# A change to a kernel

A Trainium2 kernel in raw Bass. Each change is traced through the code before it is run; then its result is given, and at the end why.

## The inputs

From the reference program:

~~~python
D_MODEL = 1024
BATCH = 1
SEQ = 512
DEPTH = 2
N_META = 16
MLA_HEADS = 8
Q_LORA = 384
KV_LORA = 256
QK_NOPE = 64
QK_ROPE = 32
V_HEAD = 64
ROPE_THETA = 10000.0
Q_BLOCK = 128
HG_HEADS = 4
HG_KDIM = 128
HG_VDIM = 128
HG_CHUNK = 64
D_FF = 2816
EPS = 1e-6
NEG_BIG = -1e30
F_MIN = 1e-20
MLA_WIDTH = MLA_HEADS * V_HEAD
HG_FWIDTH = HG_HEADS * HG_KDIM
HG_WIDTH = HG_HEADS * HG_VDIM
IN_SPLITS = (Q_LORA, KV_LORA, QK_ROPE, HG_FWIDTH, HG_FWIDTH, HG_WIDTH, HG_WIDTH, D_MODEL, D_MODEL)
D_IN = sum(IN_SPLITS)
DEPTH_2 = 1
SSM_WIDTH = D_MODEL // 2
SSM_GROUP = 16
SSM_GROUPS = SSM_WIDTH // SSM_GROUP
SSM_STATE = 64
N_HEADS = 8
HEAD_DIM = 64
ATTN_WIDTH = N_HEADS * HEAD_DIM
KV_DIM = HEAD_DIM
IDX_HEADS = 4
IDX_DIM = 64
INDEX_TOPK = 256
N_BRANCH = 2
D_FF_2 = -(-8 * D_MODEL // (3 * 256)) * 256
RMS_EPS = 1e-6
DT_MIN = 1e-3
DT_MAX = 1e-1
IN_SIZES = (SSM_WIDTH, ATTN_WIDTH, KV_DIM, KV_DIM, IDX_HEADS * IDX_DIM, IDX_DIM, IDX_HEADS, N_BRANCH * D_MODEL)
def setup_inputs(seed=0):
    out = dict(first_inputs(seed))
    for name, value in second_inputs(seed + 1).items():
        if name != "x":
            out[name + "_2"] = value
    return out
def setup_inputs(seed=0):
    import zlib
    import numpy as np
    out = dict(_drawn_inputs(seed))
    spreads = {}
    factors = {'ffn1_norm': 3.308,
     'mix_norm': 3.058,
     'q_norm': 8.0,
     'kv_norm': 8.0,
     'hg_lb_raw': 2.827,
     'hg_norm': 4.759,
     'ffn2_norm': 3.972,
     'norm1_g_2': 4.723,
     'A_re_2': 64.0,
     'A_im_2': 36.392,
     'log_dt_2': 36.976,
     'B_re_2': 51.296,
     'B_im_2': 51.168,
     'C_re_2': 51.352,
     'C_im_2': 51.816,
     'b_glu_2': 44.317,
     'q_norm_g_2': 8.0,
     'k_norm_g_2': 8.0,
     'idx_k_norm_g_2': 7.672,
     'norm2_g_2': 3.569}
    for name, (base, spread) in spreads.items():
        noise = np.random.default_rng([zlib.crc32(name.encode()), seed]).standard_normal(out[name].shape)
        drawn = base * np.exp(spread * noise) if base else spread * noise
        out[name] = __import__('jax').numpy.asarray(drawn.astype(out[name].dtype))
    for name, factor in factors.items():
        out[name] = (out[name] * factor).astype(out[name].dtype)
    return out
~~~

## The kernel

This version passes the check below. Parts that the changes do not touch are left out, as marked.

~~~python
from contextlib import ExitStack
import itertools
import numpy as np
import concourse.bass as bass
from concourse import mybir
F32 = mybir.dt.float32
F32R = mybir.dt.float32r
I32 = mybir.dt.int32
ALU = mybir.AluOpType
ACT = mybir.ActivationFunctionType
AX = mybir.AxisListType.X
P = 128
D = 1024
KD = D // P
N_META, SEQ = 16, 512
T1 = N_META + SEQ
DEPTH = 2
# ... lines 18 to 38 left out
U_HG = U_UKV + 8
U_GATE = U_HG + 16
U_PROJ = U_GATE + 16
# ... lines 42 to 44 left out
assert LAYER % 4 == 0
# ... lines 46 to 55 left out
assert len(KT1) == LAYER
# ... lines 57 to 59 left out
TT1 = [(0, 16)] + [(16 + 128 * i, 128) for i in range(4)]
# ... lines 61 to 88 left out
def build(nc, a, out):
    with ExitStack() as ctx:
# ... lines 91 to 114 left out
        rstd = at("rstd", [P, T1])
# ... lines 116 to 156 left out
        gate_stored = [ctx.enter_context(nc.semaphore(f"gate_stored{i}")) for i in range(2)]
        S = {n: ctx.enter_context(nc.semaphore(n)) for n in ("apart warm s5v_in gate_sig gates_in split_hi split_done gemm_done evacuated norm_act x_ready ss_done rms_done rstd_ok "
                  "w_prod w_own w_p1 w_read w_free w_gate w_sum w_hi w_lo w_x w_t w_thi w_tlo silu_done a_done ahi_done a_ready sig_done m_done mhi_done m_ready consts_in params_in "
# ... lines 160 to 167 left out
        gscr = nc.dram_tensor("gate_scratch", [2 * KD, P, T1], F32, kind="Internal").ap()
# ... lines 169 to 236 left out
        gates1 = gat[:, :].rearrange("p (m t) -> p m t", t=T1)
        gates2 = gat[:, 0:2 * KD * SEQ].rearrange("p (m t) -> p m t", t=SEQ)
        hgv = [gst[:, 0, :], gst[:, 1, :], negt[:, 0:T1], negt[:, T1:2 * T1]]
        HK4 = 512
        ORDINARY = 2
# ... lines 242 to 251 left out
        class Plan:
            def __init__(self, steps, slices, units):
                self.slices, self.units = slices, units
                self.tiles = [(k, kt, kk) for k, kt in units for kk in range(kt)]
                self.parts, self.done, at = [], [], 0
                for n in range(steps):
                    self.parts.append([])
                    self.done.append([])
                    for x in slices(n):
                        self.parts[-1].append(self.tiles[at:at + x])
                        self.done[-1].append([units.index((k, kt)) for k, kt, kk in self.tiles[at:at + x] if kk == kt - 1])
                        at += x
                assert at == len(self.tiles), (at, len(self.tiles))
            def ends(self, n, slot):
                return self.done[n][slot]
        class PlanHG(Plan):
# ... lines 268 to 276 stand in the diff
        KI, VW, K2, U0, Q0 = 2, 3, 4, 5, 9
        EARLY = 2
        LATE = EARLY + 7
        MORE2 = [(U_GATE2 + g, KD) for g in range(LATE, 16)] + [(U_GLU + j, 4) for j in range(4)] + [(U_PROJ2 + m, 4) for m in range(KD - 2)]
        GELU_AT, GLU_AT, HT_AT = 9, 13, 20
        def slices2(n):
            if n == 0:
                return 8, 3
            if n < 8:
                return 2, 2
            if n < 10:
                return 2, 1
            if n == 10:
                return 6, 3
            if n == 11:
                return 2, 1
# ... lines 293 to 300 left out
        class Attn:
            def __init__(self, tt, name, sets, first=0):
                self.tt, self.first, self.groups = tt, first, len(tt) - first
                self.n = self.groups * HEADS
                self.sets = sets
# ... lines 306 to 314 left out
            def score(self, n):
                return self.sets[n % 2]
            def turned(self, n, x, rows, sz):
                return bank[2][0:rows, x * 128:x * 128 + sz] if x < 4 else self.score(n)[0:rows, 1, 384:384 + sz]
        at1 = [Attn(TT1, f"mla{l}", (aux45, pair[1]), int(l == DEPTH - 1)) for l in range(DEPTH)]
# ... lines 320 to 323 left out
        def mask1(i, c0, c1):
            st, sz = TT1[i]
# ... lines 326 to 332 left out
        def _(sp):
# ... lines 334 to 343 left out
            def ffn(l, ub, gate, up, down, up0, hold=False, fs=None):
                f0, k = 0, ub
                for nf in SEGS:
                    first = ORDINARY if f0 == 0 and fs is not None else 0
                    for j in range(2 * first):
                        load(l, k + 2 * j, cols(gate, l, 0, KD, (f0 + j) * P), KD)
# ... lines 350 to 352 left out
                    with sp.Fori(0, nf // 2 - first) as i:
                        for j in range(2):
                            f, kj = f0 + 2 * first + j, k + 4 * first + 2 * j
                            pair_ = [cols(gate, l, 0, KD, f * P + i * (2 * P)), cols(up, l, 0, KD, up0 + f * P + i * (2 * P))]
# ... lines 357 to 370 left out
            for l in range(DEPTH):
# ... lines 372 to 383 left out
                tiles(l, U_GATE, a["w_in"], 2 * KD, KD, h0 + 2048)
# ... lines 385 to 397 left out
        def _(pool):
            pool.sem_inc(S["gemm_done"], SPL)
            pool.sem_inc(S["evacuated"], PAIRS)
# ... lines 401 to 444 left out
            for l in range(DEPTH):
# ... lines 446 to 452 left out
                run(l, U_GATE, [KD] * 4, 4, 2)
# ... lines 454 to 503 left out
            assert tabs[0] == 8
# ... lines 505 to 511 left out
        def _(pe):
            def gemm(l, k, kt, xs, th, i=0, ready=None, t0=0, sums=None, part=None, alone=False):
# ... lines 514 to 521 left out
                def term(kk, n):
# ... lines 523 to 526 left out
                    if 2 * th == SEQ:
                        return nc.tensor.matmul(pp[:, 0, :], wk, x[:, kk, t0:t0 + SEQ], start=first, stop=last)
                    for h in range(2):
                        mm = nc.tensor.matmul(pp[:, h, 0:th], wk, x[:, kk, t0 + h * th:t0 + (h + 1) * th], start=first, stop=last)
# ... lines 531 to 562 left out
            def winograd(l, k, n, i, fs, th):
# ... lines 564 to 578 left out
                up, gate = (wh[:, s, :], wl[:, s, :]), (wh[:, s1, :], wl[:, s1, :])
# ... lines 580 to 582 left out
                pe.wait_ge(S["w_tlo"], 4 * fs + 4)
# ... lines 584 to 592 left out
                product(1, weights(*gate, HK4), combined(3), lo=(S["split_done"], U(l, k + 1, i) + 1)).then_inc(S["gemm_done"], 1)
# ... lines 594 to 628 left out
            def proj(l, ub, y, th, yr, t0=0):
                with pe.Fori(0, KD // 4) as i:
                    for j in range(4):
                        gemm(l, ub + j, 4, y, th, i, ready=(lambda kk: (S["yo_ready"], yr + kk + 1)) if j == 0 else None, t0=t0)
            def wo(l, ub, th, m0):
                for part in (range(KD - 1), (KD - 1,)):
                    for j in range(2):
                        for kk in part:
                            if j == 0:
                                pe.wait_ge(S["m_ready"], m0 + kk + 1)
# ... lines 639 to 641 left out
            def attention(A, lhs_q, rhs_k, v_of, mask_of, between=None, after=None, tail=None):
                tt, sm = A.tt, A.sem
                ctr = {"r": 0}
                def scores(n):
                    i, h = A.at(n)
                    st, sz = tt[i]
                    K = st + sz
# ... lines 649 to 657 left out
                    for b, c0, c1 in parts:
                        mm = nc.tensor.matmul(b[0:sz, 0:c1 - c0], lhs_q(h, st, sz), rhs_k(h, c0, c1), start=True, stop=mask_of(i, c0, c1)[2] is None)
                        m0, m1, msk = mask_of(i, c0, c1)
                        if msk is not None:
                            mm = nc.tensor.matmul(b[0:sz, m0:m1], identr[:, :] if sz == P else ident[0:sz, 0:sz], msk, start=False, stop=True)
# ... lines 663 to 718 left out
            def v_turns(src, base, tiles=range(len(TT1)), free=None):
                for i in tiles:
                    st, sz = TT1[i]
# ... lines 722 to 729 left out
            for l in range(DEPTH):
# ... lines 731 to 742 left out
                def rotate(u, pa=aux45, src=SG):
                    pe.wait_ge(S["evacuated"], U(l, u) + 1 + PAIRS)
                    for h in range(2):
                        mm = nc.tensor.matmul(pa[:, h, 0:th], rotm, tm(src)[:, h * th:(h + 1) * th], start=True, stop=True)
                    mm.then_inc(S["rot_done"], 1)
                rotate(U_C + 5)
                gemm(l, U_UQ + 4, KQ, (ah, al), th)
                gemm(l, U_UQ + 5, KQ, (ah, al), th)
                for j in range(8):
                    if j == 1:
                        rotate(U_UQ + 4, aux45, GS)
                    if j == 2:
                        rotate(U_UQ + 5, aux67, SG)
                    gemm(l, U_UKV + j, KKV, (ah[:, KQ:KQ + KKV, :], al[:, KQ:KQ + KKV, :]), th,
                         ready=(lambda kk: (S["x_ready"], xb + KD + KQ + kk + 1)) if j == 0 else None)
# ... lines 758 to 764 stand in the diff
                            if kk < 2:
                                continue
                            if kk in (4, 6):
                                v_tiles(kk // 2)
                        gemm(l, k, kt, (xh, xl), th, part=(kk,), alone=True)
                        if n == slot == 0 and kk == KD - 1:
                            v_tiles(4)
                            pe.wait_ge(S["vt_copied"], l * 10 + 4)
                t0, T = real(l)
                def first_gate(x):
                    if x == 0:
                        pe.wait_ge(S["evacuated"], U(l, U_GATE) + PAIRS)
                        gemm(l, U_GATE, KD, (xh, xl), T // 2, t0=t0)
                pe.wait_ge(S["evacuated"], U(l, U_HG) + PAIRS)
                for kk in range(2):
# ... lines 780 to 786 left out
                lv = 0
                for i, (st, sz) in enumerate(TT1):
                    nl = sz.bit_length()
                    for m in range(nl):
                        if m or i == 0:
                            pe.wait_ge(S["kd_ready"], l * LEVELS + lv + 1)
                        if lv >= 2:
                            pe.wait_ge(S["merged_lv"], l * LEVELS + lv - 1)
                        for h in range(HG):
# ... lines 796 to 799 left out
                            mm = nc.tensor.matmul(bank[lv % 2][0:sz, h * 128:h * 128 + n], lt, rt, start=True, stop=True)
                        mm.then_inc(S["lv_done"], 1)
                        if lv in GATE_AT[1:]:
                            gemm(l, U_GATE + GATE_AT.index(lv), KD, (xh, xl), T // 2, t0=t0)
                        lv += 1
                    more_tiles = i < len(TT1) - 1
# ... lines 806 to 815 left out
                    pe.wait_ge(S["merged_lv"], l * LEVELS + lv)
# ... lines 817 to 844 left out
                for x in range(KD):
                    gemm(l, U_PROJ + x, 4, (ah[:, 0:4, :], al[:, 0:4, :]), T // 2, t0=t0,
# ... lines 847 to 852 left out
                proj(l, U_PROJ + KD, (ah[:, 4:8, :], al[:, 4:8, :]), T // 2, l * 8 + 4, t0)
# ... lines 854 to 953 left out
            def more2(n, slot):
                for k, kt, kk in PLAN2.parts[n][slot]:
# ... lines 956 to 973 left out
        def _(act):
# ... lines 975 to 982 left out
            def ahead(l, k, i=0, turns=1):
                kts = KT2 if l is None else KT1 + KT1[:AHEAD]
                if k + AHEAD < len(kts):
                    first = 0 if turns > 1 else 4 * i if isinstance(i, int) else 0
                    n = {kts[k + AHEAD + first + 4 * t] for t in range(turns)}
                    assert len(n) == 1
# ... lines 989 to 992 left out
            def rms(n, T, width, dst, pa=aux45, e=0, f=1.0):
                act.wait_ge(S["ss_done"], n + 1)
                nc.scalar.activation(halves(dst[:, 0:T], T), pa[:, :, 0:T // 2], ACT.Sqrt, scale=1.0 / (width * f * f),
# ... lines 996 to 1015 left out
            def ffn(l, ub, fi, T, nrm, gain, last, hook=None, fs=None, own=None):
# ... lines 1017 to 1020 left out
                for g, nf in enumerate(SEGS):
                    def turn(i, turns, k=k, f0=f0, g=g, tile0=0, early=False):
                        if fs is not None and not early:
                            w_his(l, k + 3, wpair(fs, g, i), i)
                        for j in range(2):
                            n = fi * FT + f0 + j + i * 2
                            if j == 1 and fs is not None and not early:
                                act.wait_ge(S["w_gate"], wpair(fs, g, i) + 1)
                            else:
                                act.wait_ge(S["evacuated"], U(l, k + 2 * j, i) + 1 + PAIRS)
                            nc.scalar.activation(tm(SG, T), tm(GS, T), ACT.Silu).then_inc(S["silu_done"], 1)
                            if j == 0 and fs is not None and not early:
                                act.wait_ge(S["w_prod"], wpair(fs, g, i) * 5 + 6)
                                nc.scalar.activation(tm(SQA)[:, 0:T // 2], wbank[0][:, 0:T // 2], ACT.Copy).then_inc(S["w_p1"], 1)
                            else:
                                ahead(l, k + 2 * j, i, turns)
                            act.wait_ge(S["a_done"], n + 1)
# ... lines 1038 to 1044 stand in the diff
                    peel = nf != KD
                    early = ORDINARY if g == 0 and fs is not None else 0
                    if early:
                        for i in range(early):
                            turn(i, 1, early=True)
                        with act.Fori(0, nf // 2 - early) as i:
                            turn(i, nf // 2 - early, k + 4 * early, f0 + 2 * early, tile0=2 * early)
                    else:
                        with act.Fori(0, nf // 2 - peel) as i:
                            turn(i, nf // 2 - peel)
                    if peel:
                        turn(nf // 2 - 1, 1)
                    k += 2 * nf
                    if g == len(SEGS) - 1:
                        last(l, k, nrm, gain, T)
                    elif hook is not None:
# ... lines 1061 to 1067 left out
            def residual(l, ub, nrm, gain, T):
# ... lines 1069 to 1072 left out
                rms(nrm, T, D, rstd)
            def residual_twice(l, ub, nrm, gain, T):
# ... lines 1075 to 1082 left out
                    ahead(l, ub + m)
                act.wait_ge(S["ss_done"], nrm + 1)
                nc.scalar.activation(halves(rstd2[:, :], T), aux45[:, :, 0:T // 2], ACT.Copy, scale=EPS).then_inc(S["f_var"], 1)
                rms(nrm, T, D, rstd)
            def store(l, ub, nrm, gain, T):
                for m in range(KD):
                    ahead(l, ub + m)
                    act.wait_ge(S["evacuated"], U(l, ub + m) + 1 + PAIRS)
                    act.dma_start(out[m * P:(m + 1) * P, :], hT[:, m, N_META:T1]).then_inc(S["stored"], 16)
            def gate(l, ub, g, T, sets):
                act.wait_ge(S["evacuated"], U(l, ub + g) + 1 + PAIRS)
                if l is None:
                    ins = nc.scalar.activation(gst[:, g % 2, 0:T], gst[:, g % 2, 0:T], ACT.Tanh, scale=0.5)
                else:
                    ins = nc.scalar.activation(gst[:, g % 2, 0:T], gst[:, g % 2, 0:T], ACT.Sigmoid)
                ins.then_inc(S["gate_sig"], 1)
# ... lines 1099 to 1109 stand in the diff
                    nc.scalar.activation(mh[:, m, 0:T], tm(MB[m % 2], T), ACT.Copy).then_inc(S["mhi_done"], 1)
                    ahead(l, ub + m)
            def attention(A, between=None, scale=None):
                tt, sm = A.tt, A.sem
                for n in range(A.n):
                    i, h = A.at(n)
                    st, sz = tt[i]
                    K = st + sz
                    act.wait_ge(sm["max_done"], n + 1)
                    if n >= 2:
                        act.wait_ge(sm["pt_done"], rounds_until(A, n - 2))
                    if K > 512:
                        src, dst = A.score(n)[0:sz, :, 0:K // 2], pbuf[n % 2][0:sz, 0:K].rearrange("p (a t) -> p a t", a=2)
                    else:
                        src, dst = A.score(n)[0:sz, 0, 0:K], pbuf[n % 2][0:sz, 0:K]
                    nc.scalar.activation(dst, src, ACT.Exp, bias=nmx[0:sz, n:n + 1], scale=1.0 if scale is None else scale[0:sz, n:n + 1],
# ... lines 1126 to 1143 left out
            rms(0, T1, D, rstd)
            for l in range(DEPTH):
# ... lines 1146 to 1166 left out
                def hg_inputs(n):
                    for slot in range(2):
                        for q in PLANS[l].ends(n, slot):
                            ahead(l, U_HG + q)
                    if n == PLANS[l].silu:
                        act.wait_ge(S["evacuated"], U(l, U_HG + 8) + PAIRS)
                        for x in (HQ, HGT):
                            for j in range(4):
                                nc.scalar.activation(x[:, j, :], x[:, j, :], ACT.Silu).then_inc(S["hg_act"], 1)
                    if n == PLANS[l].sig:
                        act.wait_ge(S["evacuated"], U(l, U_HG + 12) + PAIRS)
                        for j in range(4):
                            nc.scalar.activation(HK[:, j, :], HF[:, j, :], ACT.Sigmoid, scale=-1.0)
                            nc.scalar.activation(HF[:, j, :], HF[:, j, :], ACT.Sigmoid).then_inc(S["hg_act"], 1)
                attention(at1[l], hg_inputs)
                for i, (st, sz) in enumerate(TT1):
                    act.wait_ge(S["vt_done"], l * 10 + 5 + i + 1)
                    nc.scalar.activation(vtok2[0:sz, i, :], bank[3 - i % 2][0:sz, :], ACT.Copy).then_inc(S["vt_copied"], 1)
                t0, T = real(l)
# ... lines 1186 to 1194 stand in the diff
                                             ACT.Copy).then_inc(S["kht_copied"], 1)
                    else:
# ... lines 1197 to 1205 stand in the diff
                act.wait_ge(S["o_evac"], l * 5 + 5)
                for h in range(HG):
                    nc.scalar.activation(tm(HSQ[h]), HQ[:, h, :], ACT.Square).then_inc(S["hgsq"], 1)
                act.wait_ge(S["hgss"], l + 1)
                nc.scalar.activation(halves(tm(HRMS), T1), aux45[:, :, 0:T1 // 2], ACT.Sqrt,
                                     scale=1.0 / 128, bias=eps[:, 0:1]).then_inc(S["hgrms"], 1)
                ahead(l, U_PROJ)
                ahead(l, U_PROJ + 1)
                for h in range(HG):
                    act.wait_ge(S["yb_in"], l * HG + h + 1)
                    nc.scalar.activation(ah[:, 4 + h, :], tm((A32, SQ)[h % 2]), ACT.Copy).then_inc(S["ybhi"], 1)
                    for x in range(2 if h < HG - 1 else 0):
                        ahead(l, U_PROJ + 2 + 2 * h + x)
                merged(l, U_PROJ + KD, T, l * KD)
                residual(l, U_WO, nb + 3, lambda m: gcur[:, 2 * KD + m:2 * KD + m + 1], T)
                if l < DEPTH - 1:
                    ffn(l, U_F2, l * 2 + 1, T, nb + 4, lambda m: gcur[:, 3 * KD + m:3 * KD + m + 1], residual, None, 1,
                        lambda m: gcur[:, 2 * KD + m:2 * KD + m + 1])
            def s5_tables(g, m):
                if (g, m) == (0, 0):
                    for dst, name in ((Br, "B_re"), (Bi, "B_im"), (Cr, "C_re"), (Ci, "C_im")):
                        act.dma_start(dst.rearrange("p g c -> p (g c)"), a[name]).then_inc(S["s5_par"], 16)
# ... lines 1228 to 1243 left out
            def gates(g0, g1):
                for g in range(g0, g1):
                    gate(None, U_GATE2, g, SEQ, DEPTH)
# ... lines 1247 to 1263 left out
            def relu(n):
                K = 128 * (n // 4 + 2)
# ... lines 1266 to 1321 left out
            gates(0, EARLY)
# ... lines 1323 to 1326 left out
            for b in range(4):
                if b < 3:
                    rows_of_chunk(b + 1)
                gates(EARLY + 2 * b, EARLY + 2 * b + 1)
# ... lines 1331 to 1339 left out
                if b < 3:
                    gates(EARLY + 2 * b + 1, EARLY + 2 * b + 2)
            def s5_out(n):
# ... lines 1343 to 1349 left out
                for slot in range(2 if n else 0):
                    for q in PLAN2.ends(n - 1, slot):
                        if LATE + q < 16:
                            gates(LATE + q, LATE + q + 1)
                    for q in PLAN2.ends(n - 2, slot) if n >= 2 else ():
# ... lines 1355 to 1362 left out
                if n == GLU_AT:
                    for x in range(2):
                        act.wait_ge(gate_stored[x], (DEPTH * KD + KD) * 16)
                    act.wait_ge(S["gemm_done"], U(None, U_GLU) + SPL)
                    act.dma_start(gates2, gscr[:, :, 0:SEQ].rearrange("m p t -> p m t")).then_inc(S["gates_in"], 16)
# ... lines 1368 to 1378 left out
            assert [MORE2[q][0] - U_PROJ2 for n in range(30) for x in range(2) for q in PLAN2.ends(n, x)][-1] == 4
# ... lines 1380 to 1389 left out
        def _(dve):
            step = Seq(dve, S["dve_step"])
            v = nc.vector
            def evac(l, k, dst, scale, th, i=0, alone=False):
                dve.wait_ge(S["gemm_done"], U(l, k, i) + 1 + SPL)
                v.tensor_tensor(halves(dst, th), psum_pair(0 if alone else k, th), halves(scale, th), ALU.mult).then_inc(S["evacuated"], 1)
            def evac_tanh(k, dst, gate):
                dve.wait_ge(S["gemm_done"], U(None, k) + 1 + SPL)
                v.scalar_tensor_tensor(dst, gate, 1.0, psum_pair(k, SEQ // 2).rearrange("p a t -> p (a t)"), ALU.add, ALU.mult).then_inc(S["evacuated"], 1)
# ... lines 1399 to 1405 left out
            def inv_rms(n, T, dst, count=None):
                dve.wait_ge(S["rms_done"], n + 1)
                v.reciprocal(dst[:, 0:T], dst[:, 0:T]).then_inc(S["rstd_ok"], 1)
# ... lines 1409 to 1414 left out
            def residual(l, ub, factor, t0, nrm, gain, T):
                for m in range(KD):
                    add_residual(l, ub + m, m, factor, T)
                    prep(t0 + m, hT[:, m, T1 - T:T1], gain(m), xh[:, m, 0:T], xl[:, m, 0:T], T, m == 0)
                inv_rms(nrm, T, rstd)
            def residual_twice(l, ub, factor, t0, gain, T):
                def tile(m):
                    dve.wait_ge(S["norm_act"], t0 + m + 1)
# ... lines 1423 to 1428 left out
                    for dst, sq in ((SQA, SQ2[m % 2]), (A32, (SG, US)[m % 2])):
                        if m == 0:
                            ins = v.tensor_copy(tm(dst, T), tm(sq, T))
                        else:
                            ins = v.tensor_tensor(tm(dst, T), tm(dst, T), tm(sq, T), ALU.add)
# ... lines 1434 to 1462 left out
            def w_tlo(fs, kk, th):
                dve.wait_ge(S["w_thi"], 4 * fs + kk + 1)
                v.tensor_tensor(wtl(th)[:, :, kk, :], wt32(th)[:, :, kk, :], wth(th)[:, :, kk, :].bitcast(F32), ALU.subtract).then_inc(S["w_tlo"], 1)
            def winograd(l, k, n, i, T):
# ... lines 1467 to 1484 left out
                v.tensor_tensor(tm(GS, T), tm(GS, T), rstd[:, 0:T], ALU.mult).then_inc(S["w_gate"], 1)
                dve.wait_ge(S["w_prod"], n * 5 + 10)
                dve.wait_ge(S["w_read"], n * 3 + 3)
                v.tensor_tensor(tm(US)[:, th:T], d, u4, ALU.add).then_inc(S["w_free"], 1)
                dve.wait_ge(S["w_free"], n + 2)
                v.tensor_tensor(tm(US, T), tm(US, T), rstd[:, 0:T], ALU.mult).then_inc(S["w_own"], 1)
                dve.wait_ge(S["w_own"], n * 3 + 3)
            def ffn(l, ub, fi, T, factor, last, hook=None, fs=None, own=None):
                k, f0, th = ub, 0, T // 2
                apart(dve)
                def activated(n, tile):
                    dve.wait_ge(S["silu_done"], n + 1)
                    v.tensor_tensor(tm(A32, T), tm(SG, T), tm(US, T), ALU.mult).then_inc(S["a_done"], 1)
                    dve.wait_ge(S["ahi_done"], n + 1)
                    fsl = bass.ds(tile, 1)
                    v.tensor_tensor(al[:, fsl, 0:T].rearrange("p o t -> p (o t)"), tm(A32, T),
                                    ah[:, fsl, 0:T].rearrange("p o t -> p (o t)").bitcast(F32), ALU.subtract).then_inc(S["a_ready"], 1)
                for g, nf in enumerate(SEGS):
                    early = ORDINARY if g == 0 and fs is not None else 0
# ... lines 1504 to 1519 stand in the diff
                            if j == 1 and fs is not None:
                                winograd(l, kj, wpair(fs, g, i), i, T)
                            else:
                                if fs is not None:
                                    w_sums(l, kj + 2, wpair(fs, g, i), i)
                                evac(l, kj, tm(GS, T), rstd[:, 0:T], th, i)
                                dve.wait_ge(S["gemm_done"], U(l, kj + 1, i) + 1 + SPL)
                                v.tensor_tensor(halves(tm(US, T), th), psum_pair(kj + 1, th), halves(rstd[:, 0:T], th),
                                                ALU.mult).then_inc(S["evacuated"], 1 if fs is None else 3)
                                dve.wait_ge(S["evacuated"], U(l, kj + 1, i) + 1 + PAIRS)
                            activated(fi * FT + f0 + tile, tile)
                    k += 2 * nf
                    if g < len(SEGS) - 1 and hook is not None:
                        for m in range(KD):
                            add_residual(l, k + m, m, factor, T)
# ... lines 1535 to 1543 left out
            def gate(l, ub, g, T, sets, scale):
                if g >= 2:
                    dve.wait_ge(gate_stored[g % 2], sets * (KD * 16) + g // 2 * 16)
                evac(l, ub + g, gst[:, g % 2, 0:T], scale, T // 2)
            def gated(l, k, m, gates, T):
                if l is None:
                    return evac_tanh(k, gates[:, m, :], gates[:, m, :])
                evac(l, k, gates[:, m, :], gates[:, m, :], T // 2)
            def merged(l, ub, gates, T, m0):
                def lo(m):
                    dve.wait_ge(S["mhi_done"], m0 + m + 1)
                    v.tensor_tensor(ml[:, m, 0:T], tm(MB[m % 2], T), mh[:, m, 0:T].bitcast(F32), ALU.subtract).then_inc(S["m_ready"], 1)
                for m in range(KD):
                    if m >= 2:
                        dve.wait_ge(S["m_ready"], m0 + m - 1)
                    buf = tm(MB[m % 2], T)
                    if l is None:
                        evac_tanh(ub + m, buf, gates[:, KD + m, :])
                    else:
                        evac(l, ub + m, buf, gates[:, KD + m, :], T // 2)
                    dve.wait_ge(S["evacuated"], U(l, ub + m) + 1 + PAIRS)
                    v.tensor_tensor(buf, buf, gates[:, m, :], ALU.add).then_inc(S["m_done"], 1)
# ... lines 1566 to 1568 left out
            def attention(A, out_to, between=None, before=None, scale=None, tail=None):
                tt, sm = A.tt, A.sem
                ctr = {"r": 0}
                def row_max(n):
                    i, h = A.at(n)
                    st, sz = tt[i]
                    K = st + sz
# ... lines 1576 to 1655 left out
            inv_rms(0, T1, rstd)
            for l in range(DEPTH):
# ... lines 1658 to 1665 left out
                for j in range(KQ + KKV):
                    evac(l, U_C + j, ckr[:, j, :], rstd[:, :], th)
# ... lines 1668 to 1681 left out
                evac(l, U_C + 5, tm(SG), rstd[:, :], th)
# ... lines 1683 to 1708 left out
                def v_copies(*tiles):
                    for i in tiles:
                        st, sz = TT1[i]
                        dve.wait_ge(S["vt_done"], l * 10 + i + 1)
                        v.tensor_copy(vtok[0:sz, i, :], bank[3 - i % 2][0:sz, :]).then_inc(S["vt_copied"], 1)
                v_copies(0, 1)
                hg_dst = [x[:, j, :] for x in (HQ, HGT, HF) for j in range(4)] + hgv
                def hg_evac(n, slot):
                    if n == slot == 0:
                        v_copies(2, 3, 4)
                    for q in PLANS[l].ends(n, slot):
                        evac(l, U_HG + q, hg_dst[q], rstd[:, :], th, alone=True)
                def hg_inputs(n):
                    hg_evac(n, 1)
                    if PLANS[l].f <= n < PLANS[l].f + 4:
                        j = n - PLANS[l].f
                        dve.wait_ge(S["hg_act"], l * 12 + 8 + j + 1)
                        step(v.tensor_scalar(HF[:, j, :], HF[:, j, :], pcur[:, 9 + j:10 + j], pcur[:, 5 + j:6 + j], ALU.mult, ALU.add))
                        v.tensor_scalar(HF[:, j, :], HF[:, j, :], 1e-20, None, ALU.max)
                        step(v.tensor_scalar(HK[:, j, :], HK[:, j, :], pcur[:, 9 + j:10 + j], None, ALU.mult))
                attention(at1[l], oT, hg_inputs, lambda n: hg_evac(n, 0))
# ... lines 1730 to 1737 stand in the diff
                    def blk(x, m, st=st, sz=sz):
                        return x[:, :, st:st + sz].rearrange("p h (b m) -> p h b m", m=m)
                    def merge(m, n, sz=sz):
                        dve.wait_ge(S["lv_done"], l * LEVELS + n + 1)
                        if n >= 1:
                            dve.wait_ge(S["merged_lv"], l * LEVELS + n)
                        apart(dve)
                        dst = attnT[0:sz, :, 0:sz]
                        msk = mask_i[0:sz, m:m + 1, 0:sz]
                        src = bank[n % 2][0:sz, :].rearrange("p (h t) -> p h t", h=HG)
                        if m == 0:
                            v.copy_predicated(dst, msk.broadcast_to([sz, HG, sz]), src[:, :, 0:sz]).then_inc(S["merged_lv"], 1)
                        else:
                            hm = 1 << (m - 1)
                            nb_ = sz // (2 * hm)
                            v.copy_predicated(dst.rearrange("p h (b m) -> p h b m", m=2 * hm)[:, :, :, hm:],
# ... lines 1754 to 1758 left out
                    dve.wait_ge(S["kd_ready"], l * LEVELS + lv + 1)
# ... lines 1760 to 1762 left out
                    due(lv)
                    lv += 1
                    for m in range(1, nl):
# ... lines 1766 to 1768 left out
                        if m >= 3:
                            dve.wait_ge(S["lv_done"], l * LEVELS + lv - 1)
                        v.tensor_tensor(qd[m % 2][:, :, 0:sz // 2].rearrange("p h (b m) -> p h b m", m=hm), blk(HQ, 2 * hm)[:, :, :, hm:], fb[:, :, :, hm:], ALU.mult)
                        v.tensor_tensor(blk(kd[m % 2], 2 * hm, 0)[:, :, :, 0:hm], blk(HK, 2 * hm)[:, :, :, 0:hm], sb[:, :, :, 0:hm],
                                        ALU.mult).then_inc(S["kd_ready"], 1)
                        dve.wait_ge(S["kd_ready"], l * LEVELS + lv + 1)
                        due(lv)
                        nb_ = sz // (2 * hm)
                        step(v.tensor_tensor(sb[:, :, :, 0:hm], sb[:, :, :, 0:hm],
                                             fb[:, :, :, 2 * hm - 1:2 * hm].broadcast_to([P, HG, nb_, hm]), ALU.mult))
                        step(v.tensor_tensor(fb[:, :, :, hm:], fb[:, :, :, hm:],
                                             fb[:, :, :, hm - 1:hm].broadcast_to([P, HG, nb_, hm]), ALU.mult))
                        merge(m - 1, lv - 1)
                        lv += 1
                    if i < len(TT1) - 1:
                        v.tensor_tensor(kh[:, :, 0:sz], HK[:, :, st:st + sz], suf[:, :, 0:sz], ALU.mult)
# ... lines 1785 to 1791 stand in the diff
                    if i == 0:
                        v.tensor_copy(Sst[:, :, :], ds).then_inc(S["s_ready"], 1)
                    else:
                        for h in range(HG):
                            ins = v.scalar_tensor_tensor(Sst[:, h, :], Sst[:, h, :], HF[:, h, st + sz - 1:st + sz], ds[:, h, :], ALU.mult, ALU.add)
                        ins.then_inc(S["s_ready"], 1)
                    dve.wait_ge(S["s_ready"], l * 4 + i + 1)
                for j in range(4):
                    dve.wait_ge(S["oth"], l * 4 + j + 1)
                    v.tensor_tensor(al[:, j, t0:T1], oT[:, j, t0:T1], ah[:, j, t0:T1].bitcast(F32), ALU.subtract).then_inc(S["yo_ready"], 1)
                def hg_out(h):
                    dve.wait_ge(S["hgb"], l * HG + h + 1)
                    step(v.tensor_tensor(halves(tm(US), th), (aux67, aux45)[h % 2][:, :, 0:th], halves(HQ[:, h, :], th), ALU.mult))
                    v.scalar_tensor_tensor(tm((A32, SQ)[h % 2]), tm(US), pcur[:, 13:14], HGT[:, h, :], ALU.mult, ALU.mult).then_inc(S["yb_in"], 1)
# ... lines 1806 to 1812 stand in the diff
                        dve.wait_ge(S["hgrms"], l + 1)
                        v.reciprocal(tm(HRMS), tm(HRMS)).then_inc(S["hginv"], 1)
                    if 3 <= x < 7:
# ... lines 1816 to 1821 stand in the diff
                    ffn(l, U_F2, l * 2 + 1, T, 0.5,
                        lambda k: residual(l, k, 0.5, xb + 2 * KD + KQ + KKV, nb + 4, lambda m: gcur[:, 3 * KD + m:3 * KD + m + 1], T),
                        None, 1, lambda m: gcur[:, 2 * KD + m:2 * KD + m + 1])
            n2 = 1 + DEPTH * NORMS
            X2 = KD + DEPTH * TILES
            th = SEQ // 2
            def reduce_angle(x, t):
                step(v.tensor_scalar(t, x, 1.0 / (2 * np.pi), MAGIC, ALU.mult, ALU.add))
                step(v.tensor_scalar(t, t, MAGIC, None, ALU.subtract))
                for part in (TWO_PI_HI, TWO_PI_MID, TWO_PI_LO):
                    step(v.scalar_tensor_tensor(x, t, -part, x, ALU.mult, ALU.add))
                return v.tensor_scalar(x, x, PI_IN, -PI_IN, ALU.min, ALU.max)
            def turns(y, t):
                step(v.tensor_scalar(t, y, MAGIC, MAGIC, ALU.add, ALU.subtract))
                return v.tensor_tensor(y, y, t, ALU.subtract)
            ar, ai = s5v[:, 0:GRP], s5v[:, GRP:2 * GRP]
# ... lines 1838 to 1841 left out
            def discretise():
# ... lines 1843 to 1877 left out
                for dst, (x1, y1), (x2, y2), op in ((cr, (nr, ar), (abi, ai), ALU.add), (ci, (abi, ar), (nr, ai), ALU.subtract)):
# ... lines 1879 to 1881 left out
                    step(v.tensor_tensor(dst, c0_, den, ALU.mult))
# ... lines 1883 to 1885 left out
                for n, (dst, x1, x2, op) in enumerate(((Dr, Br, Bi, ALU.subtract), (Di, Bi, Br, ALU.add))):
                    step(v.tensor_tensor(b_t, x2, cib, ALU.mult))
                    step(v.tensor_tensor(dst, x1, crb, ALU.mult))
                    ins = v.tensor_tensor(dst, dst, b_t, op)
# ... lines 1890 to 1902 left out
            assert next(pieces, None) is None
            dve.wait_ge(S["coef_ok"], 1)
            rstd1 = rstd[:, 0:SEQ]
# ... lines 1906 to 1920 left out
            def gates(g0, g1):
                for g in range(g0, g1):
                    gate(None, U_GATE2, g, SEQ, DEPTH, rstd2[:, :])
            def index_score(n):
                i, h = n // 4 + 1, n % 4
                K = 128 * (i + 1)
# ... lines 1927 to 1961 left out
            for j in range(13):
                evac(None, U_IN2 + j, dsts[j], rstd2[:, :], th)
                if j == 0:
                    inv_rms(n2 - 1, SEQ, rstd, n2 + 1)
# ... lines 1966 to 1982 left out
            gates(0, 1)
# ... lines 1984 to 1987 left out
            gates(1, EARLY)
            for b in range(4):
# ... lines 1990 to 2002 left out
                                ALU.subtract).then_inc(S["st_ok"], 1)
                dve.wait_ge(S["st_ok"], b + 1)
                gates(EARLY + 2 * b, EARLY + 2 * b + 1)
                if b < 3:
                    angles(b + 1)
                    pick(4)
                    gates(EARLY + 2 * b + 1, EARLY + 2 * b + 2)
                else:
                    pick(2)
            def more2(n, slot):
                for q in PLAN2.ends(n, slot):
                    k = MORE2[q][0]
                    if k < U_GLU:
                        gates(k - U_GATE2, k - U_GATE2 + 1)
                    elif k < U_PROJ2:
                        dve.wait_ge(S["gemm_done"], U(None, k) + 1 + SPL)
# ... lines 2019 to 2025 stand in the diff
                pick(1)
                if n == 28:
                    dve.wait_ge(S["oth"], DEPTH * 4 + 2)
                    v.tensor_tensor(al[:, 0:4, 0:384], oT[:, :, 0:384], ah[:, 0:4, 0:384].bitcast(F32), ALU.subtract)
                j = n - GELU_AT + 4
                if 0 <= j < 4:
                    dve.wait_ge(S["y_in"], 64)
                    uv = uT[:, j, :].rearrange("p (c j) -> p j c", j=CH)
                    v.scalar_tensor_tensor(uv, uv, vec[:, V_D + j:V_D + j + 1], yT[:, j, :].rearrange("p (j c) -> p j c", j=CH),
                                               ALU.mult, ALU.add).then_inc(S["gl_in"], 1)
                if GELU_AT + 1 <= n < GELU_AT + 3:
                    for j in range(2 * (n - GELU_AT - 1), 2 * (n - GELU_AT - 1) + 2):
                        dve.wait_ge(S["gl_act"], 2 * j + 2)
                        v.tensor_tensor(al[:, j, 0:SEQ], uT[:, j, :], ah[:, j, 0:SEQ].bitcast(F32), ALU.subtract).then_inc(S["gl_ready"], 1)
                j = n - GLU_AT - 1
# ... lines 2041 to 2051 left out
            def proj_evac(x):
                k = U_PROJ2 + KD - 2 + x
                evac_tanh(k, gates2[:, KD - 2 + x, :], gates2[:, KD - 2 + x, :])
# ... lines 2055 to 2058 left out
            merged(None, U_PROJ2 + KD, gates2, SEQ, DEPTH * KD)
# ... lines 2060 to 2065 left out
def shape_constants():
# ... lines 2067 to 2079 left out
    for lv in range(8):
        half = 1 << lv >> 1
        same = s == t if lv == 0 else (s >> lv == t >> lv) & (s & half == 0) & (t & half != 0)
        c[:, C_MASK + lv * P:C_MASK + (lv + 1) * P] = same
# ... lines 2084 to 2094 left out
def layouts(x):
# ... lines 2096 to 2109 left out
    u, q2, k2, v2, qi, ki, wi, gates = np.split(w, np.cumsum([512, 512, 64, 64, 256, 64, 4]), axis=1)
    f["w_in_2"] = np.concatenate([u, q2, k2, k2, v2, wi, np.zeros((D, 60), w.dtype), qi, ki, ki, gates], axis=1)
# ... lines 2112 to 2137 left out
~~~

## The check

Each version is built for the chip and then run in the instruction-level simulator with its race detector on. The run must end, and the outputs must be finite and agree with the reference within bounds. A version can fail by a data race, a semaphore race, a deadlock, NaN or inf, wrong values, a read of memory that it has not written, or a refusal by the build. The simulator fills memory that was never written with NaN and refuses most reads of bytes that still belong to an earlier tile. The race detector takes semaphore waits and drains, with what follows from them, as order. Queue order serves between TensorE's matmuls and transposes, except in the row-tile case below; on another engine it does not order a compute instruction's write after an earlier compute instruction's read, whatever the distance. It also counts as data races, when nothing orders them, two engines on one PSUM bank and 32-partition quadrant, reads included; two matmuls from different row tiles of one tiling mode into one bank and quadrant; and two Pool instructions in which different Q7 cores both read or both write the same 16 partitions, the cores being counted from each operand's start partition. A wait on an engine's compute instruction covers its earlier compute instructions. Most reads of SBUF or PSUM bytes last written under another tensor's name are refused, padding included.

## Change 1, to the kernel above

~~~diff
--- before.py
+++ after.py
@@ -268,9 +268,10 @@
             def __init__(self, steps, pattern, whole, silu, sig, f):
                 self.silu, self.sig, self.f = silu, sig, f
                 super().__init__(steps, lambda n: (KD, sum(pattern(n))) if n in whole else pattern(n), [(U_HG + q, KD) for q in range(16)])
-        PLANS = (PlanHG(40, lambda n: ((1, 2), (1, 2), (1, 1))[n % 3] if n < 39 else (0, 0), (0, 24, 33), 23, 32, 34),
-                 PlanHG(32, lambda n: (2, 2) if n < 26 else (0, 0), (0, 16, 24), 15, 23, 25))
-        GATE_AT = (0, 3, 5, 7, 9, 11, 14, 16, 18, 20, 23, 25, 27, 30, 32, 35)
+        PLANS = (PlanHG(40, lambda n: ((0, 3), (0, 3), (0, 2))[n % 3] if n < 39 else (0, 0), (0, 24, 33), 23, 32, 34),
+                 PlanHG(32, lambda n: (0, 4) if n < 26 else (0, 0), (0, 16, 24), 15, 23, 25))
+        GATE_AT = (0, 1, 5, 7, 9, 11, 13, 15, 17, 19, 21, 23, 25, 29, 31, 33)
+        OUT_AT = GATE_AT[1:] + (35,)
         def real(l):
             return (N_META, SEQ) if l == DEPTH - 1 else (0, T1)
         IN2 = (10, 11, 12, 9, 8, 0, 1, 2, 3, 4, 5, 6, 7)
@@ -758,7 +759,7 @@
                 def v_tiles(*tiles):
                     v_turns(lambda j, st, sz: vT[j][:, st:st + sz], l * 10, tiles)
                 def hg_slice(n, slot):
-                    if n == 1 and slot == 0:
+                    if n == slot == 1:
                         pe.wait_ge(S["vt_copied"], l * 10 + 5)
                     for k, kt, kk in PLANS[l].parts[n][slot]:
                         if n == slot == 0:
@@ -1038,7 +1039,7 @@
                             nc.scalar.activation(ah[:, bass.ds(tile0 + j + i * 2, 1), 0:T].rearrange("p o t -> p (o t)"), tm(A32, T),
                                                  ACT.Copy).then_inc(S["ahi_done"], 1)
                             ahead(l, k + 2 * j + 1, i, turns)
-                            for kk in ((0,), (1, 2), (3,), ())[2 * i + j] if early else ():
+                            for kk in (2 * i + j,) if early else ():
                                 w_thi(fs, kk, T // 2)
                                 if kk < 2:
                                     w_tile(fs, kk + 2, T, own)
@@ -1099,11 +1100,11 @@
                 act.wait_ge(S["gate_sig"], sets * (2 * KD) + g + 1)
                 act.dma_start(gscr[g, :, 0:T], gst[:, g % 2, 0:T]).then_inc(gate_stored[g % 2], 16)
                 ahead(l, ub + g)
-            def gates_back(l, ub, T, dst, sets):
+            def gates_back(l, ub, T, dst, sets, m0):
                 for x in range(2):
-                    act.wait_ge(gate_stored[x], sets * (KD * 16) + KD * 16)
+                    act.wait_ge(gate_stored[x], sets * (KD * 16) + (m0 + KD) // 2 * 16)
                 act.wait_ge(S["gemm_done"], U(l, ub + 2 * KD) + SPL)
-                act.dma_start(dst, gscr[:, :, 0:T].rearrange("m p t -> p m t")).then_inc(S["gates_in"], 16)
+                act.dma_start(dst[:, m0:m0 + KD, :], gscr[m0:m0 + KD, :, 0:T].rearrange("m p t -> p m t")).then_inc(S["gates_in"], 16)
             def merged(l, ub, T, m0):
                 for m in range(KD):
                     act.wait_ge(S["m_done"], m0 + m + 1)
@@ -1186,9 +1187,15 @@
                 lv = g = 0
                 for i, (st, sz) in enumerate(TT1):
                     lv += sz.bit_length()
-                    while g < 2 * KD - 1 and GATE_AT[g + 1] < lv:
+                    while g < 2 * KD - 1 and OUT_AT[g] < lv:
                         gate(l, U_GATE, g, T, l)
                         g += 1
+                    if i == len(TT1) - 1:
+                        assert g == 2 * KD - 1
+                        gates = gates2 if T == SEQ else gates1
+                        gates_back(l, U_GATE, T, gates, l, 0)
+                        gate(l, U_GATE, g, T, l)
+                        gates_back(l, U_GATE, T, gates, l, KD)
                     if i < len(TT1) - 1:
                         act.wait_ge(S["kht_done"], l * 4 + i + 1)
                         nc.scalar.activation(khT[0:sz, :, :], bank[3][0:sz, :].rearrange("p (h k) -> p h k", h=HG),
@@ -1197,9 +1204,6 @@
                         act.wait_ge(S["kq_ready"], l * 5 + i + 1)
                         for j in range(4):
                             nc.scalar.activation(ah[:, j, t0:T1], oT[:, j, t0:T1], ACT.Copy).then_inc(S["oth"], 1)
-                        assert g == 2 * KD - 1
-                        gate(l, U_GATE, g, T, l)
-                        gates_back(l, U_GATE, T, gates2 if T == SEQ else gates1, l)
                     act.wait_ge(S["o_done"], l * 5 + i + 1)
                     nc.scalar.activation(HQ[:, :, st:st + sz], bank[2].rearrange("p (h t) -> p h t", h=HG)[:, :, 0:sz],
                                          ACT.Copy, scale=128 ** -0.5).then_inc(S["o_evac"], 1)
@@ -1504,16 +1508,16 @@
                     for j in range(2 * early):
                         evac(l, k + 2 * j, tm(GS, T), rstd[:, 0:T], th)
                         if j >= 1:
-                            w_tlo(fs, (0, 2, 3)[j - 1], th)
+                            w_tlo(fs, j - 1, th)
                         if j == 1:
                             w_tokens(fs, 1, T, own)
                         evac(l, k + 2 * j + 1, tm(US, T), rstd[:, 0:T], th)
                         dve.wait_ge(S["evacuated"], U(l, k + 2 * j + 1) + 1 + PAIRS)
                         activated(fi * FT + j, j)
-                        if j == 1:
-                            w_tlo(fs, 1, th)
                         if j < 3:
                             w_tokens(fs, (0, 2, 3)[j], T, own)
+                    if early:
+                        w_tlo(fs, 3, th)
                     with dve.Fori(0, nf // 2 - early) as i:
                         for j in range(2):
                             kj, tile = k + 4 * early + 2 * j, 2 * early + j + i * 2
@@ -1730,8 +1734,8 @@
                 t0, T = real(l)
                 gates = gates2 if T == SEQ else gates1
                 def due(lv):
-                    if lv in GATE_AT[1:]:
-                        gate(l, U_GATE, GATE_AT.index(lv) - 1, T, l, rstd[:, t0:T1])
+                    if lv in OUT_AT:
+                        gate(l, U_GATE, OUT_AT.index(lv), T, l, rstd[:, t0:T1])
                 lv = 0
                 for i, (st, sz) in enumerate(TT1):
                     nl = sz.bit_length()
@@ -1785,7 +1789,6 @@
                     v.tensor_tensor(qt[:, :, 0:sz], HQ[:, :, st:st + sz], HF[:, :, st:st + sz], ALU.mult).then_inc(S["kq_ready"], 1)
                     merge(nl - 1, lv - 1)
                     if i == len(TT1) - 1:
-                        gate(l, U_GATE, 2 * KD - 1, T, l, rstd[:, t0:T1])
                         continue
                     dve.wait_ge(S["ds_done"], l * 4 + i + 1)
                     ds = bank[3].rearrange("p (h v) -> p h v", h=HG)
@@ -1806,7 +1809,7 @@
                 def hg_lo(h):
                     dve.wait_ge(S["ybhi"], l * HG + h + 1)
                     v.tensor_tensor(al[:, 4 + h, :], tm((A32, SQ)[h % 2]), ah[:, 4 + h, :].bitcast(F32), ALU.subtract).then_inc(S["yo_ready"], 1)
-                dve.wait_ge(S["gates_in"], l * 16 + 16)
+                dve.wait_ge(S["gates_in"], l * 32 + 16)
                 for x in range(KD):
                     gated(l, U_PROJ + x, x, gates, T)
                     if x == 0:
@@ -1816,6 +1819,7 @@
                         hg_lo(x - 3)
                     if 2 <= x < 6:
                         hg_out(x - 2)
+                dve.wait_ge(S["gates_in"], l * 32 + 32)
                 merged(l, U_PROJ + KD, gates, T, l * KD)
                 residual(l, U_WO, 1.0, xb + KD + KQ + KKV, nb + 3, lambda m: gcur[:, 2 * KD + m:2 * KD + m + 1], T)
                 if l < DEPTH - 1:
@@ -2019,7 +2023,7 @@
                         v.tensor_copy(halves(glu[k - U_GLU], th), psum_pair(k, th)).then_inc(S["evacuated"], 1)
                     else:
                         if k == U_PROJ2:
-                            dve.wait_ge(S["gates_in"], DEPTH * 16 + 16)
+                            dve.wait_ge(S["gates_in"], DEPTH * 32 + 16)
                         gated(None, k, k - U_PROJ2, gates2, SEQ)
             def s5_out(n):
                 more2(n, 1)
~~~

### Trace

1. The hunks, in order.
   - Plans: the `PLANS` patterns move tiles from slot 0 to slot 1. `GATE_AT` changes, and a new `OUT_AT` is made of its tail plus 35.
   - PE: the `vt_copied` wait of `hg_slice` moves from (n=1, slot 0) to (1, 1).
   - ACT ffn, early turns: `w_thi` now handles one kk per turn.
   - ACT `gates_back`: gains `m0`, moves half of `gscr` per DMA, and adds 16 to `gates_in` each time.
   - ACT HG loop: both halves are now issued in the last tile, before the `kq_ready` wait.
   - DVE ffn: `w_tlo` is reordered, with kk=3 after the early loop.
   - DVE `due`: uses `OUT_AT`, and the separate last gate is removed.
   - DVE waits: `l*32+16` before the first projections, `l*32+32` before `merged`, and `DEPTH*32+16` in the second block.

2. Plan sums. For layer 0, 39 steps in 13 groups of 3+3+2 give 104, and three whole steps add 8 each, so 128 = 16*8. For layer 1, 26*4+24 = 128. The assertion in `Plan` holds. After n=0, layer 0 stands at 11 tiles, then 14, 16, 19, 22, 24. Units end exactly at the end of slot 1 for n%3==2, and n=24 starts at 72, a multiple of 8. No slot opens a new unit behind one that ended in it, except the whole steps, where slot 0 finishes a unit before slot 1 begins, as before. In layer 1, 12, 16, 20, 24 also end cleanly. Each unit still ends at the same n, so the `silu`, `sig` and `f` steps see the same evacuated units.

3. Does moving the `vt_copied` wait expose v tile 4? At n=0 the PE still waits `l*10+4`, which covers the copies of tiles 0 to 3. With the new pattern slot 0 of n=1 has no parts. DVE does `v_copies(2, 3, 4)` in its n=0, slot 0 work, before its later work of that step. The PE lines that read `vtok` first and write bank[3] first are left out, so this stays a small uncertainty with nothing printed against it.

4. Gate schedule. The level count is 5+4*8 = 37, so lv runs 0 to 36. `OUT_AT` = 1,5,7,9,11,13,15,17,19,21,23,25,29,31,33,35. PE issues gate g after level `GATE_AT[g]`. DVE evacuates g in `due(OUT_AT[g])`, always at a later level.
   - First trip: gate 0 is issued in `first_gate` and evacuated at lv 1, while PE issues gate 1 after level 1.
   - Middle: gate 6 is issued after level 13 and evacuated at 15. It waits for gate 4's store, which ACT issues in tile 1.
   - Last: gate 15 is issued after 33 and evacuated at 35. It waits for gate 13's store, which ACT issues in tile 4 before gate 14.

   PE level L needs merge L-2, which DVE finished before `due(L)`. No cycle appears.

5. ACT loop counts. Tile ends are 5, 13, 21, 29, 37. Gates handled are 0; 1-4; 5-8; 9-11; 12-14. At the last tile g = 15, so `assert g == 2 * KD - 1` holds. Units still have their `ahead` in ascending order, and each tile's gemms (2-5 in tile 1, for example) run at most one gate beyond those ACT handles there.

6. Can the first `gates_back` overwrite `xh`/`xl` or read unstored gates? Its `gate_stored` target is `sets*128 + 8//2*16` = +64 on each parity, that is gates 0 to 7. DVE waits for the store of g-2 before filling the staging slot for g, and ACT's store of g follows that evacuation, so each parity has at most one store in flight; +64 means exactly its first four. The second target is (8+8)//2*16 = 128, all eight. The wait on `gemm_done` at `U(l, U_PROJ)+SPL` still covers gate 15's gemm, the last reader of `xh`/`xl` before the projection. The allocation of `gat` is left out, so whether it shares bytes with HG scratch protected earlier by `kq_ready` is not shown. Its size, 16*528 words, matches `xh` plus `xl`.

7. Could ACT hang there? It waits for gemm 15, which needs DVE to reach lv 33 and evacuate gate 13 at lv 31. ACT has already released those. Gate 15's evacuation at 35 needs the store of 13, already issued. It closes.

8. The early ffn turns. ACT now does `w_thi` kk=0,1,2,3 in turns 0 to 3, with `w_tile` 2 and 3 in turns 0 and 1 as before. DVE produces tokens 0 (end j=0), 1 (j=1), 2 (end j=1), 3 (end j=2). `w_tlo(0)` at j=1 needs turn 0; `w_tlo(1)` at j=2 needs turn 1; `w_tlo(2)` at j=3 needs turn 2, whose `a_done` was given at j=2; `w_tlo(3)` follows `activated` 3. Increments stay in kk order and PE waits for `4 * fs + 4`. Slices of `wt32`, `wth`, `wtl` are separate per kk. This closes.

9. The `gates_in` counts. Layer l adds 16 twice, so the base is l*32, and the second block adds one 16 after 64. The totals match, and no value is unreachable. Is the intermediate value l*32+16 unique to the first half? ACT runs:
   - `gates_back(..., l, 0)`: DMA A, `.then_inc(S["gates_in"], 16)`;
   - `gate(l, U_GATE, g, T, l)`: waits for `evacuated` and `gate_sig`, then stores gate 15;
   - `gates_back(..., l, KD)`: waits for `gate_stored` and `gemm_done`, then DMA B, the same semaphore, 16.

   None of these waits is on `gates_in`: A fills `gat`, while the `gate_stored` increments come from the stores out of `gst`.

10. Following that: A and B may both be in flight, if the `gate_stored` wait does not cover A. DVE waits `dve.wait_ge(S["gates_in"], l * 32 + 16)` and then reads `gates[:, 0..7, :]`, which is A's half. The Trainium skill's DMA page says that a DMA's 16 increments come from up to 16 engines finishing independently, that completion is not FIFO per issuing engine, and that two in-flight DMAs sharing a semaphore can satisfy an intermediate wait with a mixture. If they were, nine increments from A and seven from B would reach 16 with part of A not landed. Both being issued from ACT supplies no order by itself.

11. Does anything else order A before DVE's read or before B's issue? ACT continues with `kq_ready`, `oth`, `o_evac` and the Square work, and none waits for `gates_in`. The old code had one DMA for each multiple of 16, so its wait was unambiguous. The later wait for +32 is sound but comes after the eight `gated` calls. The case arises in layer 0 already, with base 0 and wait 16.

12. Weighing. The plan, level, gate and token changes close on counts; bank[3] and the aliases of `gat` stay unseen. The likely fault in print is the wait on `gates_in` at 16 with two DMAs adding to it. If the two are unordered, it is structural on every run for a checker that asks which increments can meet a wait. A dependent unordered read of `gates` would be its consequence, so the first report is expected to be the semaphore race in layer 0.

Verdict before the run: it fails with a semaphore race (chance of passing: 6 in 100).

### Result

The version failed with a data race.

~~~text
RaceCondition: Single-core race (core 0)
WRITE(gst_78) without proper synchronization with prior op READ(gst_78) which is PE instruction #4751, but this WRITE is only synchronized with PE instructions through #4750.
Prior Instruction I-8022 :  PE Matmult out=[dt.float32@aux67_set+512:[[1024, 16], [1, 128]]] in=[dt.float32@con_65_set:[[2931, 128], [1, 128]], dt.float32@gst_78_set:[[1056, 128], [1, 16]]] start_tensor_calc=True stop_tensor_calc=True is_transpose=True tile_size=(128, 32) tile_position=(0, 0) 
Current Instruction I-25515 : DVE TensorTensor wait:S[gemm_done]>=109 out=[dt.float32@gst_78_set:[[1056, 128], [1, 528]]] in=[dt.float32@pair0_set:[[1024, 128], [512, 2], [1, 264]], dt.float32@rstd_64_set:[[528, 128], [1, 528]]] op=AluOpType.mult  update:S[evacuated]++1
~~~

## Trying a fix

The message has DVE's evacuation of gate 0 (I-25515, `gemm_done` >= 109) overwriting `gst` while PE transpose #4751, 16 columns of `hgv[0]` = `gst[:, 0, :]`, may still read it; DVE is ordered only through #4750. `GATE_AT` with 1 makes `OUT_AT[0]` 1. At lv 1, `due(lv)` precedes `merge(0, 0)`, DVE's first `lv_done` wait; `first_gate` likely issued gate 0 ahead of the transposes. At the old level 3, merges 0 and 1 had waited for PE's level products, likely behind all turns. A repair can evacuate after such a wait. Restoring that one entry moves gate 0's evacuation and gate 1's issue together. The trace's separate doubt from steps 9 and 10 also stands: two DMAs add to `gates_in`. Here ACT will also wait for the first before issuing the second.

~~~diff
--- before.py
+++ after.py
@@ -271,5 +271,5 @@
         PLANS = (PlanHG(40, lambda n: ((0, 3), (0, 3), (0, 2))[n % 3] if n < 39 else (0, 0), (0, 24, 33), 23, 32, 34),
                  PlanHG(32, lambda n: (0, 4) if n < 26 else (0, 0), (0, 16, 24), 15, 23, 25))
-        GATE_AT = (0, 1, 5, 7, 9, 11, 13, 15, 17, 19, 21, 23, 25, 29, 31, 33)
+        GATE_AT = (0, 3, 5, 7, 9, 11, 13, 15, 17, 19, 21, 23, 25, 29, 31, 33)
         OUT_AT = GATE_AT[1:] + (35,)
         def real(l):
@@ -1196,4 +1196,5 @@
                         gates_back(l, U_GATE, T, gates, l, 0)
                         gate(l, U_GATE, g, T, l)
+                        act.wait_ge(S["gates_in"], l * 32 + 16)
                         gates_back(l, U_GATE, T, gates, l, KD)
                     if i < len(TT1) - 1:
~~~

Gate 0 now leaves at level 3, after `lv_done` waits for levels 0 and 1, and tile 0 still handles exactly one gate in ACT. The new ACT wait counts only DMAs already issued, so it adds no cycle and orders the second half's increments after the first's. All counts stay. The remaining risk is a hidden fault: scratch sharing bytes with `gat`, now filled before `kq_ready`, or a layer 1 hazard from the moved `vt_copied` wait. Passing is more likely than not. Chance of passing: 70 in 100.

The patched version passed the check.

The run confirms the two edits together, in simulation and not on a chip; it proves neither alone, and the ACT wait answers no reported fault. The place of `first_gate` relative to the transposes was guessed at left-out lines, though the message bears it out. That the level products follow the transposes in PE order rests on left-out lines too; the passing run agrees with it. The patch cures the fault. It gives up gate 1's issue after level 1 and gate 0's evacuation at level 1.

## Why change 1 failed

The check's rule decides the case: semaphore waits and drains order engines, and a wait on an engine's compute instruction covers that engine's earlier compute instructions but not its later ones. A wait for a product issued ahead of a read therefore says nothing of the read. Before the change, `GATE_AT[1]` equal to 3 put the evacuation behind DVE's waits for `lv_done`, which level matmuls raise after the transposes in PE order.

A chip would be exposed too, because the Trainium skill's overview calls unsynchronised access by two engines a real hazard: a late transpose could read gate values (not run).

The trace in hindsight. Step 4 went wrong. It took "gate 0 is issued in `first_gate` and evacuated at lv 1" and tested only the level order, the stores and cycles. It never asked who last read `gst[:, 0, :]` before the gates took it over, although the printed `hgv = [gst[:, 0, :], gst[:, 1, :], ...]` shows the alias. Listing DVE's waits up to `due(1)` would have shown that none covers that reader.

Step 12 ranked the `gates_in` wait, argued in steps 9 to 11, as the expected first report, which it was not. No run printed here reports it. By the rule for such waits it is a fault only if the increments of the second DMA are ordered neither after DVE's wait nor after the increments that this wait should count. The patched version also orders them with ACT's wait at `l * 32 + 16`.

To carry over. When an evacuation is moved to an earlier step, find every earlier tenant of its destination buffer, aliases included, and list the waits of the writing engine that cover that tenant's last read. A wait on a product issued before those reads does not cover them.
